# A change to a kernel

A Trainium2 kernel in raw Bass. Each change is traced through the code before it is run; then its result is given, and at the end why.

## The inputs

From the reference program:

~~~python
D_MODEL = 2048
BATCH = 1
SEQ = 512
DEPTH = 1
GRID_W = 64
CTX_LEN = 256
N_HEADS = 16
QK_NOPE = 128
QK_ROPE = 64
V_DIM = 128
Q_LORA = 512
KV_LORA = 512
ROPE_THETA = 10000.0
N_FOURIER_GROUPS = 4
FOURIER_GROUP_DIM = 256
FOURIER_DIM = N_FOURIER_GROUPS * FOURIER_GROUP_DIM
KV_END = KV_LORA + QK_ROPE
IN_SPLITS = (KV_LORA, KV_END, KV_END + Q_LORA, KV_END + Q_LORA + FOURIER_DIM,
             KV_END + Q_LORA + FOURIER_DIM + D_MODEL)
IN_DIM = KV_END + Q_LORA + FOURIER_DIM + 2 * D_MODEL
PEER_HEADS = 8
N_KEYS = 128
N_EXPERTS = N_KEYS * N_KEYS
PEER_KEY_DIM = 256
PEER_HALF = PEER_KEY_DIM // 2
PEER_TOPK = 16
Q_BLOCK = 128
TOKEN_BLOCK = 128
DEEPNORM_ALPHA = (2.0 * DEPTH) ** 0.25
DEEPNORM_BETA = (8.0 * DEPTH) ** -0.25
EPS = 1e-6
kernel_name = 'hybrid_mla_fnet_peer_dit_block'
_drawn_inputs = setup_inputs
def setup_inputs(seed: int = 0) -> dict:
    key = jax.random.key(seed)
    ks = jax.random.split(key, 24)
    L, D = DEPTH, D_MODEL
    def nrm(k, shape, s):
        return jax.random.normal(k, shape, jnp.float32) * s
    return {
        'x': nrm(ks[0], (BATCH, SEQ, D), 1.0),
        'c': nrm(ks[1], (BATCH, D), 1.0),
        'ctx': nrm(ks[2], (BATCH, CTX_LEN, D), 1.0),
        'c_ctx': nrm(ks[3], (D,), 1.0),
        'w_mod': nrm(ks[4], (L, D, 6 * D), 0.5 * D ** -0.5),
        'b_mod': nrm(ks[5], (L, 6 * D), 0.01),
        'w_in': nrm(ks[6], (L, D, IN_DIM), D ** -0.5),
        'b_in': nrm(ks[7], (L, IN_DIM), 0.01),
        'q_norm_g': 1.0 + nrm(ks[8], (L, Q_LORA), 0.01),
        'w_uq': nrm(ks[9], (L, Q_LORA, N_HEADS * (QK_NOPE + QK_ROPE)), Q_LORA ** -0.5),
        'kv_norm_g': 1.0 + nrm(ks[10], (L, KV_LORA), 0.01),
        'w_ukv': nrm(ks[11], (L, KV_LORA, N_HEADS * (QK_NOPE + V_DIM)), KV_LORA ** -0.5),
        'w_o_mla': nrm(ks[12], (L, N_HEADS * V_DIM, D), (N_HEADS * V_DIM) ** -0.5),
        'w_fourier': nrm(ks[13], (L, FOURIER_DIM, D), FOURIER_DIM ** -0.5),
        'w_out': nrm(ks[14], (L, D, D), DEEPNORM_BETA * D ** -0.5),
        'ln1_g': 1.0 + nrm(ks[15], (L, D), 0.01),
        'ln1_b': nrm(ks[16], (L, D), 0.01),
        'peer_wq': nrm(ks[17], (L, D, PEER_HEADS * PEER_KEY_DIM), D ** -0.5),
        'peer_keys': nrm(ks[18], (L, PEER_HEADS, 2, N_KEYS, PEER_HALF), PEER_HALF ** -0.5),
        'peer_u': nrm(ks[19], (L, N_EXPERTS, D), D ** -0.5),
        'peer_v': nrm(ks[20], (L, N_EXPERTS, D), DEEPNORM_BETA * PEER_HEADS ** -0.5),
        'ln2_g': 1.0 + nrm(ks[21], (L, D), 0.01),
        'ln2_b': nrm(ks[22], (L, D), 0.01),
    }
def setup_inputs(seed=0):
    import zlib
    import numpy as np
    out = dict(_drawn_inputs(seed))
    spreads = {}
    factors = {'ctx': 8.0,
     'c_ctx': 6.689,
     'b_mod': 8.0,
     'b_in': 8.0,
     'q_norm_g': 8.0,
     'w_uq': 8.0,
     'kv_norm_g': 8.0,
     'ln1_g': 29.01,
     'ln1_b': 30.325,
     'ln2_g': 30.124,
     'ln2_b': 31.216,
     'peer_wq': 8.0,
     'peer_keys': 8.0,
     'peer_u': 8.0,
     'peer_v': 8.0}
    for name, (base, spread) in spreads.items():
        noise = np.random.default_rng([zlib.crc32(name.encode()), seed]).standard_normal(out[name].shape)
        drawn = base * np.exp(spread * noise) if base else spread * noise
        out[name] = __import__('jax').numpy.asarray(drawn.astype(out[name].dtype))
    for name, factor in factors.items():
        out[name] = (out[name] * factor).astype(out[name].dtype)
    return out
~~~

## The kernel

This version passes the check below. Parts that the changes do not touch are left out, as marked.

~~~python
import concourse.bass as bass
from concourse import mybir
import numpy as np
from contextlib import ExitStack
fp32 = mybir.dt.float32
f32r = mybir.dt.float32r
u32 = mybir.dt.uint32
ALU = mybir.AluOpType
ACT = mybir.ActivationFunctionType
AX = mybir.AxisListType
P = 128
D, T, TC = 2048, 512, 256
DC, TB, CB = D // P, T // P, TC // P
NKEY = T + TC
# ... lines 15 to 20 left out
PH, NK, TOPK = 8, 128, 16
# ... lines 22 to 36 left out
QD = D // 4
RI = 4
GROUPS = TD // 4
P1 = GROUPS // RI
LATE = P0 + P1
SLOTS = PH * TOPK
# ... lines 43 to 48 stand in the diff
KEPT = 8
RUNS = NK // KEPT
BANKS = (6, 7, 4, 5, 0, 1, 2, 3)
# ... lines 52 to 76 left out
class Tally:
# ... lines 78 to 82 left out
    def link(self, ins):
        self.inc(ins)
        self.eng.wait_ge(self.sem, self.at)
# ... lines 86 to 89 left out
def layer_kernel(nc, a, out):
    ctx = ExitStack()
    BASE = 16640
    def sb(name, kb, shape, dt=fp32):
        return nc.alloc_sbuf_tensor_at(name, shape, dt, offset=BASE + int(kb * 1024))
    def sem(name):
        return ctx.enter_context(nc.semaphore(name))
    with ctx:
        px_d = nc.dram_tensor("px_scratch", [FD // P + 2 * DC, P, T], fp32, kind="Internal").ap()
        x1_d = nc.dram_tensor("x1_scratch", [T, D], fp32, kind="Internal").ap()
        mod_d = nc.dram_tensor("mod_scratch", [2, D], fp32, kind="Internal").ap()
# ... lines 101 to 155 left out
        kTh, kTl = sb("kTh", 74, [P, 2, NKEY], f32r), sb("kTl", 80, [P, 2, NKEY], f32r)
# ... lines 157 to 177 left out
        g1row = sb("g1row", 120, [P, D])
        ytmp = [sb(f"ytmp{s}", 194 + 2 * s, [P, 512]) for s in range(2)]
        ln_g, ln_b = sb("ln_g", 88, [P, D]), sb("ln_b", 96, [P, D])
# ... lines 181 to 210 left out
        sidx = sb("sidx", 7, [P, SLOTS], u32)
        sw = sb("sw", 7.5, [P, SLOTS])
        dots, scoef = sb("dots", 206, [P, SLOTS]), sb("scoef", 206.5, [P, SLOTS])
# ... lines 214 to 224 left out
        ring_e = [sb(f"ring_e{k}", 64 + 8 * k, [P, D]) for k in range(2)]
        ring = [sb(f"ring{k}", (168, 176, 184, 56)[k], [P, D]) for k in range(4)]
# ... lines 227 to 230 left out
        col = [sb(f"col{p}", (139, 145, 151, 157, 163, 79, 85, 203)[p], [P, 2, TD], f32r) for p in range(KEPT)]
        vDh = [sb(f"vDh{s}", (88, 8)[s], [P, 2, HALF], f32r) for s in range(2)]
# ... lines 233 to 238 stand in the diff
        affc = [sb(f"affc{s}", 5.5 + s, [P, TC]) for s in range(2)]
        ps = ctx.enter_context(nc.psum_tensor("ps", [P, 4096], fp32))
        pp = [ps[:, 1024 * k:1024 * k + 1024] for k in range(4)]
        h2tok = ps[:, 0:D]
        raw_q = praw_q[:, :, :].rearrange("p c (h n) -> p c h n", h=2)
        q_parts = [(raw_q[:, :, :, 0:NOPE], 0, 2 * NOPE), (raw_q[:, :, :, NOPE:QK], 2 * NOPE, 2 * QK)]
        pb = [pp[k // 2][:, 512 * (k % 2):512 * (k % 2) + 512] for k in range(8)]
# ... lines 246 to 255 left out
        w_hi, w_lo, w_used, w_out_ = sem("w_hi"), sem("w_lo"), sem("w_used"), sem("w_out_done")
# ... lines 257 to 266 left out
        pj_done, pj_hi, pj_lo, rope_set = sem("pj_done"), sem("pj_hi"), sem("pj_lo"), sem("rope_set")
        s_done, rope_mid, mx_set, nmx_set, exp_done, inv_set, prob_set = (
            sem(n) for n in ("s_done", "rope_mid", "mx_set", "nmx_set", "exp_done", "inv_set", "prob_set"))
        p_turned, pT_hi, pT_lo, pv_done, o_set = (
            sem(n) for n in ("p_turned", "pT_hi", "pT_lo", "pv_done", "o_set"))
# ... lines 272 to 290 left out
        ring_used = sem("ring_used")
# ... lines 292 to 295 left out
        u_turned, u_hi, u_lo, a_done, gelu_set = (sem(n) for n in ("u_turned", "u_hi", "u_lo", "a_done", "gelu_set"))
# ... lines 297 to 309 left out
        NPX = 49
        FIRST_ST = 9
        MG1 = 16
        MU = 2 * MG1
        WB = NPX + 4 * DC
# ... lines 315 to 321 stand in the diff
        def coef_at(n):
            g, k = n // (2 * KEPT), n % (2 * KEPT)
            if g == 0 and k < KEPT:
                return k
            if n >= NK - 4 or not (k < 4 or k >= 12):
                return None
# ... lines 328 to 334 stand in the diff
                sp.dma_start(vrows[n0:n1, :], src).then_inc(vec_in, 16)
            row(V_C, V_CC, a["c"][0].rearrange("(r n) -> r n", n=P))
            row(V_CC, V_QG, a["c_ctx"].rearrange("(r n) -> r n", n=P))
# ... lines 338 to 347 left out
            def mod_group(g, s):
                if not isinstance(g, int) or g >= 2:
# ... lines 350 to 357 left out
            def px_block(b, s):
                if not isinstance(b, int) or b >= 2:
                    sp.wait_ge(w_lo, b - 1)
                if isinstance(b, int) and b == 4:
# ... lines 362 to 365 left out
                at = b * P if isinstance(b, int) and b < 4 else (b - 5) * P + C_CQ
# ... lines 367 to 385 left out
            sp.wait_ge(w_lo, NPX)
# ... lines 387 to 397 left out
            sp.wait_ge(pj_done, 10 * (HEADS // 2 - 1) + 3)
            sp.dma_start(dtraw[:, :, :, :], a["k_dft_t"].rearrange("w (b p) s -> p w b s", p=P)).then_inc(dft_in, 16)
            sp.dma_start(dcraw[:, :, :, :], a["k_dft_c"].rearrange("w (b p) c -> p w b c", p=P)).then_inc(dft_in, 16)
            for ss in st_done:
                sp.wait_ge(ss, 16 * ((NPX - FIRST_ST) // 2))
# ... lines 403 to 410 left out
            def merge_loads(m, s):
                sp.wait_ge(w_lo, 2 * m + NPX - 1)
                sp.dma_start(wraw[1][:, :, :], wo_v[:, :, bass.ts(m, P)]).then_inc(w_in_[1], 16)
                sp.wait_ge(w_lo, 2 * m + NPX)
# ... lines 415 to 432 left out
            sp.wait_ge(w_lo, NM)
# ... lines 434 to 442 left out
            sp.dma_start(g1row[:, :], mod_d[0:1, :].to_broadcast([P, D])).then_inc(res_in, 16)
# ... lines 444 to 446 left out
            sp.dma_start(ln_g[:, :], a["ln1_g"][0:1, :].to_broadcast([P, D])).then_inc(par_in, 16)
            sp.dma_start(ln_b[:, :], a["ln1_b"][0:1, :].to_broadcast([P, D])).then_inc(par_in, 16)
# ... lines 449 to 468 left out
            with sp.Fori(1, DC // 2) as i:
                for s in (1, 0):
                    sp.wait_ge(w_lo, 2 * i + NO - s)
# ... lines 472 to 484 left out
            def pre_store(i, s):
                sp.wait_ge(gelu_set, i + 1)
# ... lines 487 to 519 left out
            pre_load(LATE + 2, 0)
            pre_store(LATE - 1, 1)
            pre_load(LATE + 3, 1)
            pre_store(LATE, 0)
            for k in range(4):
                route_store(GROUPS, 1, k)
            with sp.Fori(LATE // 2 + 1, LATE // 2 + 3) as i:
# ... lines 527 to 529 left out
            def v_load(n):
                run, half, pair, p = place(n)
                if n >= 2:
                    sp.wait_ge(w_lo, WB + n - 1)
# ... lines 534 to 545 left out
            def x_load(b):
                if b == 0:
                    sp.wait_ge(ring_used, 2 * SLOTS)
# ... lines 549 to 560 left out
            with sp.Fori(LATE // 2 + 3, NK // 2 - 1) as i:
# ... lines 562 to 567 left out
            coef_loads(2)
            pre_store(NK - 1, 1)
            for n in range(3, NK):
# ... lines 571 to 583 stand in the diff
                if n == 16:
                    sp.wait_ge(x1_stored, 16 * TB)
                    sp.dma_start(ln2_g[:, :], a["ln2_g"][0:1, :].to_broadcast([P, D])).then_inc(fin_in, 16)
                    sp.dma_start(ln2_b[:, :], a["ln2_b"][0:1, :].to_broadcast([P, D])).then_inc(fin_in, 16)
# ... lines 588 to 591 left out
            for ss in st_done:
                sp.wait_ge(ss, 16 * ((NPX - FIRST_ST) // 2))
        def w_loaded(b):
            if isinstance(b, int):
# ... lines 596 to 598 left out
        def _(pool):
# ... lines 600 to 615 left out
            def unit(s, at):
                pool.wait_ge(mu_in[s], at)
                pool.tensor_tensor(mbuf[s][:, :, :], mbuf[s][:, :, :], silu[:, :, 0:1].to_broadcast([P, DC, P]),
                                   ALU.mult).then_inc(mu_prod, 1)
# ... lines 620 to 622 left out
            with pool.Fori(0, 16) as i:
                for s in range(2):
                    unit(s, 16 * i + 16)
                    store(2 * i + 8 + s, s)
            pool.wait_ge(pw_lo, 2)
            with pool.Fori(1, HEADS // 2) as p:
                pool.wait_ge(pw_hi, 2 * p + 1)
                for src, c0, c1 in q_parts:
                    ins = pool.tensor_tensor(pql[:, :, c0:c1].rearrange("p c (h n) -> p c h n", h=2), src,
                                             pqh[:, :, c0:c1].rearrange("p c (h n) -> p c h n", h=2).bitcast(fp32),
                                             ALU.subtract)
                ins.then_inc(pw_lo, 1)
# ... lines 635 to 641 stand in the diff
                pool.tensor_tensor(rstd[:, k:k + 1], vare[:, k:k + 1], mhalf[:, k:k + 1], ALU.pow).then_inc(rstd_set, 1)
            for n, k in enumerate(LN_ORDER):
# ... lines 644 to 648 left out
            with pool.Fori(0, DC // 2) as m:
                for s in (3, 4):
                    unit(s, 16 * m + 16)
# ... lines 652 to 658 left out
            def gather_early(k):
                if k >= 2:
                    pool.wait_ge(ring_used, k - 1)
                pool.indirect_dma_start(ring_e[k % 2][:, :], None, u_rows, bass.IndirectOffsetOnAxis(
                    ap=sidx[:, k:k + 1], axis=0)).then_inc(ring_in[k % 2], 16)
            def gather_u(k):
                n = k - EARLY
                if n >= 4:
                    pool.wait_ge(ring_used, k - 3)
                pool.indirect_dma_start(ring[n % 4][:, :], None, u_rows, bass.IndirectOffsetOnAxis(
                    ap=sidx[:, k:k + 1], axis=0)).then_inc(ring_in[n % 4], 16)
            def gather_v(k):
                n = LEFT + k
                pool.wait_ge(ring_used, SLOTS + k - 3)
                pool.indirect_dma_start(ring[n % 4][:, :], None, v_rows, bass.IndirectOffsetOnAxis(
# ... lines 674 to 686 left out
            with pool.Fori(P0 // 2, LATE // 2 + 1) as i:
# ... lines 688 to 691 left out
            for i in range(LATE + 2, NK):
                for k in range(rows_before(i), rows_before(i) + 1):
                    if k == EARLY + 3:
                        pool.wait_ge(r_stored[1], 64 * (TD // RT // 2) + 16)
                    gather_u(k)
                u_low(i, i % 2, 0)
# ... lines 698 to 703 stand in the diff
                inv_std(b, 12 + b)
        @block.scalar
        def _(act):
            ch = Tally(act, act_chain)
# ... lines 708 to 711 left out
            act.activation(swap[:, :], swap_f[:, :], ACT.Copy).then_inc(swap_set, 1)
            def mod_group(g, s):
                act.wait_ge(wm_used, g + 1)
                act.activation(modrow[:, bass.ts(g, 256)], pb[s][0:2, 0:256], ACT.Copy).then_inc(mod_set, 1)
# ... lines 716 to 719 left out
            for c in range(DC):
# ... lines 721 to 726 left out
                ch.inc(act.activation(affc[s][:, :], pb[2 + s][:, 0:TC], ACT.Identity,
                                      scale=modT[:, M_SC1 + c, 1:2], bias=modT[:, M_SH1 + c, 1:2]))
                act.wait_ge(act_chain, ch.at)
                act.activation(hxh[:, c, :], affx[s][:, :], ACT.Copy)
                act.activation(hch[:, c, :], affc[s][:, :], ACT.Copy).then_inc(h_hi, 1)
            def w_split(b, s, at, n=DC):
                act.wait_ge(w_in_[s], at)
                if not isinstance(b, int) or b >= 2:
                    act.wait_ge(w_used, b - 1)
                act.activation(wh[s][:, 0:n, :], wraw[s][:, 0:n, :], ACT.Copy).then_inc(w_hi, 1)
            def col_of(n):
                return vecT[:, bass.ds(n, 1)]
            def px_store(b, s, n, slot, func):
                act.wait_ge(w_used, b + 1)
                if not isinstance(n, int) or n >= 2:
# ... lines 742 to 746 left out
            for b in range(11):
# ... lines 748 to 760 left out
                if b == 4:
                    act.wait_ge(w_out_, 5)
                    act.wait_ge(vec_copied, 1)
                    act.activation(krh[:, :], kr[:, :], ACT.Copy).then_inc(kr_hi, 1)
                if b == 6:
                    act.wait_ge(kr_roped, 1)
                    act.activation(krh[:, :], kr[:, :], ACT.Copy).then_inc(kr_hi, 1)
                if b == 7:
                    for k in range(LC):
                        act.wait_ge(lora_scaled, k + 1)
                        act.activation(ckvh[:, k, :], ckv[:, k, :], ACT.Copy).then_inc(lora_hi, 1)
                if b == 10:
                    for k in range(LC):
                        act.wait_ge(lora_scaled, LC + k + 1)
                        act.activation(cqh[:, k, :], cq[:, k, :], ACT.Copy).then_inc(lora_hi, 1)
# ... lines 776 to 786 left out
            def pair_split(p, which):
                act.wait_ge(pw_in, 32 * p + 32)
                if which == 0:
                    for src, c0, c1 in q_parts:
                        ins = act.activation(pqh[:, :, c0:c1].rearrange("p c (h n) -> p c h n", h=2), src, ACT.Copy)
                    ins.then_inc(pw_hi, 1)
                else:
                    act.activation(pkh[:, :, :], praw_kv[:, :, :], ACT.Copy).then_inc(pw_hi, 1)
            def tile_hi(p, n, dst, src):
                act.wait_ge(pj_done, 10 * p + n + 1)
                act.activation(dst, src, ACT.Copy).then_inc(pj_hi, 1)
            def f_high(g):
                for cb in range(2):
                    act.wait_ge(f_turned, 2 * g + cb + 1)
                    act.activation(fh[:, :, P * cb:P * cb + P], pb[cb][:, :].rearrange("p (b c) -> p b c", b=TB),
                                   ACT.Copy).then_inc(f_hi, 1)
            def g_high(g, n):
                act.wait_ge(g_done, 4 * g + n + 1)
                act.activation(gh[:, n % 2, n // 2, :], pb[2 + n][:, :], ACT.Copy).then_inc(g_hi, 1)
            def y_high(g):
                for k in range(2):
                    act.wait_ge(y_done, 2 * g + k + 1)
                    act.activation(yh[:, 2 * g + k, :], pb[6 + k][:, :], ACT.Copy).then_inc(y_hi, 1)
            def queries(p, after0=None, after1=None, after2=None):
                tile_hi(p, 0, qrh[:, :], pb[5][:, :])
                if after0:
                    after0()
                tile_hi(p, 1, qh[:, 0, :], pb[0][:, :])
                if after1:
                    after1()
                tile_hi(p, 2, qh[:, 1, :], pb[1][:, :])
# ... lines 818 to 820 left out
                act.wait_ge(pj_done, 10 * p + 4)
                act.activation(qrh[0:ROPE, :], rt[0][0:ROPE, :], ACT.Copy)
                act.activation(qrl[ROPE:P, :], rt[0][ROPE:P, :], ACT.Copy).then_inc(pj_hi, 1)
# ... lines 824 to 830 stand in the diff
                    if n % 4 == 0 and (n > 0 or not isinstance(p, int) or p > 0):
                        act.wait_ge(pv_done, 2 * p + n // 4)
                    act.activation(pTh[:, :, P * (n % 4):P * (n % 4) + P],
                                   pp[3][:, 0:NKEY].rearrange("p (k t) -> p k t", k=KB), ACT.Copy).then_inc(pT_hi, 1)
                def keep_out(h):
                    act.wait_ge(pv_done, 2 * p + h + 1)
                    act.activation(oT[:, bass.ds(2 * p + h, 1), :].rearrange("p a t -> p (a t)"), pb[4 + h][:, :],
                                   ACT.Copy).then_inc(o_set, 1)
                def weigh(n):
                    act.wait_ge(nmx_set, 8 * p + n + 1)
                    if n >= 2 or not isinstance(p, int) or p > 0:
# ... lines 842 to 847 left out
                for n in range(6):
# ... lines 849 to 851 left out
                    if n in (1, 3, 5):
                        v = n // 2
                        tile_hi(p, 7 + v, vh[:, 2 * v:2 * v + 2, :, :],
                                B[(7 + v) % 2][:, :].rearrange("p (b h d) -> p b h d", b=2, h=2))
                    if n == 2 and not last:
                        pair_split(p + 1, 0)
                act.wait_ge(pj_done, 10 * p + 10)
                if last:
                    act.wait_ge(dft_in, 32)
                    for w in range(2):
                        ins = act.activation(dth[:, w, :, :], dtraw[:, w, :, :], ACT.Copy)
# ... lines 863 to 867 left out
                if last:
# ... lines 869 to 873 left out
                    act.activation(dch[:, :, :, :], dcraw[:, :, :, :], ACT.Copy).then_inc(dft_hi, 1)
# ... lines 875 to 878 left out
            act.wait_ge(w_used, NPX)
            pair_split(0, 0)
            pair_split(0, 1)
            for ss in st_done:
                act.wait_ge(ss, 16 * ((NPX - FIRST_ST) // 2))
# ... lines 884 to 888 left out
            def split_out(c):
                act.activation(oh[:, 4 * c:4 * c + 4, :], oT[:, 4 * c:4 * c + 4, :], ACT.Copy).then_inc(o_hi, 1)
# ... lines 891 to 899 left out
            act.wait_ge(o_set, HEADS)
# ... lines 901 to 915 left out
            def out_high(u):
                act.wait_ge(o_in[u % 4], 16 * (O0[u % 4] + u // 4) + 16)
                act.activation(ohi[u % 4][:, :, :], oraw[u % 4][:, :, :], ACT.Copy).then_inc(w_hi, 1)
            out_high(0)
            act.wait_ge(w_used, NM)
            for c in range(4):
                act.wait_ge(merged_set, 4 * c + 4)
                act.activation(mh[:, 4 * c:4 * c + 4, :], merged[:, 4 * c:4 * c + 4, :], ACT.Copy).then_inc(m_hi, 1)
# ... lines 924 to 935 left out
            def q_split(b, s, at):
                act.wait_ge(w_in_[s], at)
                act.wait_ge(w_used, b - 1)
                act.activation(w2h[s][:, :, :], w2raw[s][:, :, :], ACT.Copy).then_inc(w_hi, 1)
# ... lines 940 to 943 left out
            for c in range(DC):
# ... lines 945 to 951 left out
                act.activation(h2h[:, c, :], aff2[c % 4][:, :], ACT.Copy).then_inc(h2_hi, 1)
            q_split(NO + 1, 0, 16 * 46 + 64)
            for k in range(4):
                act.wait_ge(keys_turned, k + 1)
                act.activation(keyh[:, 4 * k:4 * k + 4, :], pb[4 + k][:, :].rearrange("p (n k) -> p n k", n=4),
                               ACT.Copy).then_inc(key_hi, 1)
            def q_block(n, s):
# ... lines 959 to 961 left out
                act.activation(pq[0][s][:, :], pb[s][:, :], ACT.Copy).then_inc(pq_hi, 1)
            def keep_score(n, s):
                act.wait_ge(sc_done, n + 1)
                act.activation(score[:, :, bass.ds(n, 1), :].rearrange("p b a k -> p b (a k)"),
                               pb[2 + s][:, :].rearrange("p (b k) -> p b k", b=TB), ACT.Copy).then_inc(sc_set, 1)
# ... lines 967 to 981 left out
            def pre_hi(i, s, h):
                act.wait_ge(u_turned, 2 * i + h + 1)
                if not isinstance(i, int) or i >= 2:
                    act.wait_ge((u_half, a_done)[h], i - 1)
                act.activation(pTuh[s][:, 8 * h:8 * h + 8, :], pT[s][:, 8 * h:8 * h + 8, :], ACT.Copy).then_inc(u_hi, 1)
            def pre_gelu(i, s):
                act.wait_ge(a_done, i + 1)
                act.wait_ge(g_stored[s], 8 * (i - s) + 16)
                act.activation(act_g[s][:, :], pb[4 + s][:, 0:TD], ACT.Gelu).then_inc(gelu_set, 1)
# ... lines 991 to 1014 left out
            def keep_route(g, k, slot, q):
                act.wait_ge(r_done, g + 1)
                act.activation(route[slot][:, :, 4 * q:4 * q + 4].rearrange("p i t -> p t i"),
                               pb[k][:, :].rearrange("p (t i) -> p t i", t=4), ACT.Copy).then_inc(r_set, 1)
# ... lines 1019 to 1049 left out
            with act.Fori(LATE // 2, NK // 2 - 2) as i:
# ... lines 1051 to 1053 left out
            def down_v(n, s):
                act.wait_ge(v_in[s], 8 * (n - s) + 16)
                if not isinstance(n, int) or n >= 2:
                    act.wait_ge(w_used, WB + n - 1)
                act.activation(vDh[s][:, :, :], vraw[s][:, :, :], ACT.Copy).then_inc(w_hi, 1)
            def down_coef(c):
# ... lines 1060 to 1063 left out
                act.activation(coh[p][:, :, :], gel[c % 2][:, :, :], ACT.Copy).then_inc(co_hi, 1)
# ... lines 1065 to 1074 left out
            pre_hi(NK - 1, 1, 1)
            down_coef(1)
            pre_gelu(NK - 2, 0)
# ... lines 1078 to 1088 stand in the diff
            dve.wait_ge(vec_turned, 1)
            dve.tensor_copy(vecT[:, :], pb[4][:, 0:V_ROWS])
            dve.tensor_copy(bmodT[:, :], pb[5][:, 0:96]).then_inc(vec_copied, 1)
            dve.wait_ge(vec_copied, 1)
            dve.wait_ge(silu_exp, 1)
            ch.link(dve.tensor_scalar(silu_t[:, :], silu_t[:, :], 1.0, None, ALU.add))
            ch.link(dve.reciprocal(silu_t[:, :], silu_t[:, :]))
            for w in range(2):
                ins = dve.tensor_tensor(silu[:, :, w], vecT[:, DC * w:DC * w + DC], silu_t[:, DC * w:DC * w + DC], ALU.mult)
# ... lines 1098 to 1103 left out
            ch.link(ins)
            for n in range(len(tok)):
                ins = dve.bn_aggr(mv[:, n, :], stats[:, n, :, :].rearrange("p q s -> p (q s)"))
            ch.link(ins)
# ... lines 1108 to 1113 left out
            ch.link(dve.tensor_tensor(modT[:, 0:MU, :], pb[6][:, 0:2 * MU].rearrange("p (n w) -> p n w", w=2),
# ... lines 1115 to 1123 left out
            def w_split(b, s, n=DC):
                dve.wait_ge(w_hi, b + 1)
                dve.tensor_tensor(wl[s][:, 0:n, :], wraw[s][:, 0:n, :], wh[s][:, 0:n, :].bitcast(fp32),
                                  ALU.subtract).then_inc(w_lo, 1)
# ... lines 1128 to 1231 left out
            def pair_split(p, which):
                dve.wait_ge(pw_hi, 2 * p + which + 1)
                if which == 0:
                    for src, c0, c1 in q_parts:
                        ins = dve.tensor_tensor(pql[:, :, c0:c1].rearrange("p c (h n) -> p c h n", h=2), src,
# ... lines 1237 to 1241 left out
            def tile_lo(p, n, dst, src, hi, more=None):
                dve.wait_ge(pj_hi, 10 * p + n + 1)
                ins = dve.tensor_tensor(dst, src, hi.bitcast(fp32), ALU.subtract)
                if more is not None:
                    ins = more()
                ins.then_inc(pj_lo, 1)
            def rope_part(p):
                tile_lo(p, 0, qrl[:, :], pb[5][:, :], qrh[:, :],
                        lambda: dve.tensor_tensor(rt[0][:, :], pb[5][:, :], rot[:, 0, :], ALU.mult))
            def queries(p, after0=None, after1=None, after2=None):
# ... lines 1252 to 1254 left out
                tile_lo(p, 1, ql[:, 0, :], pb[0][:, :], qh[:, 0, :])
                if after1:
                    after1()
                tile_lo(p, 2, ql[:, 1, :], pb[1][:, :], qh[:, 1, :])
                if after2:
                    after2()
                dve.wait_ge(pj_done, 10 * p + 4)
# ... lines 1262 to 1266 left out
                dve.tensor_tensor(qrl[0:ROPE, :], rt[0][ROPE:P, :], qrl[ROPE:P, :].bitcast(fp32),
                                  ALU.subtract).then_inc(pj_lo, 1)
# ... lines 1269 to 1275 stand in the diff
                    dve.reduce_max(rmx[:, n:n + 1], pp[n % 2][:, 0:NKEY], AX.X).then_inc(mx_set, 1)
                    dve.wait_ge(mx_set, 8 * p + n + 1)
# ... lines 1278 to 1292 left out
                for n in range(6):
# ... lines 1294 to 1298 left out
                    if n in (1, 3, 5):
                        v = n // 2
                        tile_lo(p, 7 + v, vl[:, 2 * v:2 * v + 2, :, :],
                                B[(7 + v) % 2][:, :].rearrange("p (b h d) -> p b h d", b=2, h=2),
# ... lines 1303 to 1323 left out
            for ss in st_done:
                dve.wait_ge(ss, 16 * ((NPX - FIRST_ST) // 2))
# ... lines 1326 to 1357 left out
            def out_low(u):
                dve.wait_ge(w_hi, NM + u + 1)
                lo(olo[u % 4][:, :, :], oraw[u % 4][:, :, :], ohi[u % 4][:, :, :]).then_inc(w_lo, 1)
            def merge(m, s, last=False):
                mod_reduce(m + 32, 2, s)
                dve.wait_ge(w_lo, 2 * m + NPX + 2)
                dve.wait_ge(gate_in[s], 16 * (m - s) + 32)
                dve.wait_ge(w_used, 2 * m + NPX + 1)
# ... lines 1366 to 1370 left out
                dve.wait_ge(w_used, 2 * m + NPX + 2)
                dve.tensor_tensor(mt[1][:, :], pb[0][:, :], gate[s][:, 1, :], ALU.mult).then_inc(w_out_, 1)
                dve.wait_ge(w_out_, 2 * m + NPX + 2)
# ... lines 1374 to 1452 left out
            def q_split(b, s):
                dve.wait_ge(w_hi, b + 1)
                lo(w2l[s][:, :, :], w2raw[s][:, :, :], w2h[s][:, :, :]).then_inc(w_lo, 1)
# ... lines 1456 to 1516 left out
            def u_turn(i, s, h):
                c = slice(8 * h, 8 * h + 8)
                dve.wait_ge(u_in[s], 32 * (i - s) + 64)
                if not isinstance(i, int) or i >= 2:
                    dve.wait_ge((u_half, a_done)[h], i - 1)
# ... lines 1522 to 1529 left out
            def dot_early(k):
                dve.wait_ge(ring_in[k % 2], 16 * (k // 2) + 16)
                dve.scalar_tensor_tensor(out=ring_e[k % 2][:, :], in0=ring_e[k % 2][:, :], scalar=1.0, in1=h2tok,
                                         op0=ALU.mult, op1=ALU.mult, accum_out=dots[:, k:k + 1]).then_inc(ring_used, 1)
            def top_experts(b, i):
# ... lines 1535 to 1575 left out
                tk.link(dve.tensor_scalar(bpos[:, 1, :, :], besti[:, :, :], 15, None, ALU.bitwise_and))
                dve.tensor_copy(smalls[:, 0, :], best[:, :, 0])
                tk.link(dve.tensor_copy(bposf[:, :, :, :], bpos[:, :, :, :]))
                dve.tensor_tensor(best[:, :, :], best[:, :, :], smalls[:, 0, :].unsqueeze(2).to_broadcast([P, PH, TOPK]),
                                  ALU.subtract).then_inc(tk_diff, 1)
                for w in range(2):
                    turn(14 + 3 * w)
                    tk.link(dve.tensor_tensor(
# ... lines 1584 to 1588 left out
                    tk.link(dve.tensor_tensor(pv, pv, tf[:, w].unsqueeze(2).to_broadcast([P, PH, TOPK, TOPK]), ALU.mult))
                    turn(16 + 3 * w)
                    tk.link(dve.tensor_reduce(chosen[:, w, :], pick[:, :, :], AX.X, ALU.add))
                dve.wait_ge(tk_exp, b + 1)
                tk.link(dve.tensor_reduce(smalls[:, 1, :], best[:, :, :], AX.X, ALU.add))
                tk.link(dve.reciprocal(smalls[:, 2, :], smalls[:, 1, :]))
                tk.link(dve.tensor_tensor(chosen[:, 2, :].rearrange("p (h k) -> p h k", h=PH), best[:, :, :],
# ... lines 1596 to 1600 left out
            dve.tensor_copy(sw[:, :], chosen[:, 2, :]).then_inc(tk_chosen, 1)
# ... lines 1602 to 1608 left out
            def one_hots(g, s, both=True):
                if not isinstance(g, int) or g >= 2:
# ... lines 1611 to 1625 left out
            route_block(P0 + 1, 1, 4)
            with dve.Fori(1, P1 // 2) as r:
                for s in range(2):
# ... lines 1629 to 1638 stand in the diff
                dve.wait_ge(co_in[s], 32 * (c // 2) + 32)
                dve.tensor_tensor(gel[s][:, :, :], gel[s][:, :, :], wt[s][:, :, :], ALU.mult).then_inc(co_set, 1)
            def down_v_lo(n):
                s = n % 2
                dve.wait_ge(w_hi, WB + n + 1)
                lo(vDl[s][:, :, :], vraw[s][:, :, :], vDh[s][:, :, :]).then_inc(w_lo, 1)
# ... lines 1645 to 1648 left out
            for i in range(LATE, NK):
# ... lines 1650 to 1662 left out
                for k in range(rows_before(i), rows_before(i + 1)):
                    dot(k)
            def axpy(k):
                at = LEFT + k
                g, t = ring[at % 4][:, :], acc[:, 0, :]
                dve.wait_ge(ring_in[at % 4], ring_count(at))
                if k == 0:
                    dve.tensor_scalar(t, g, scoef[:, 0:1], None, ALU.mult).then_inc(ring_used, 1)
                else:
                    dve.wait_ge(ring_used, SLOTS + k)
                    dve.scalar_tensor_tensor(out=t, in0=g, scalar=scoef[:, k:k + 1], in1=t, op0=ALU.mult,
                                             op1=ALU.add).then_inc(ring_used, 1)
# ... lines 1675 to 1685 left out
            def gate_rows(b):
                ch.link(dve.tensor_tensor(acc[:, b, :], acc[:, b, :], g2row[:, :], ALU.mult))
            def residual(b):
                dve.wait_ge(x_back[b % 2], 16 * (b // 2) + 16)
                ch.link(dve.scalar_tensor_tensor(out=acc[:, b, :], in0=xfin[b][:, :], scalar=ALPHA, in1=acc[:, b, :],
# ... lines 1691 to 1697 left out
            def last_sum(b):
                c = slice(HALF, D)
                dve.wait_ge(half_out, TILES * (RUNS - 1) + 2 * b)
                ch.link(dve.tensor_tensor(acc[:, b, c], acc[:, b, c], last[b % 2][:, :], ALU.add))
            def half_stats(half, b):
                for q in range(2 * half, 2 * half + 2):
                    ins = dve.bn_stats(stats[:, b, q, :], acc[:, b, 512 * q:512 * q + 512])
                ch.link(ins)
            def spread(b):
                ch.link(dve.bn_aggr(mv[:, b, :], stats[:, b, :, :].rearrange("p q s -> p (q s)")))
                dve.tensor_scalar(vare[:, b:b + 1], mv[:, b, 1:2], EPS, None, ALU.add).then_inc(var_set, 1)
            def last_norm(b):
                t = acc[:, b, :]
                ch.link(dve.scalar_tensor_tensor(out=t, in0=t, scalar=mv[:, b, 0:1], in1=ln2_g[:, :], op0=ALU.subtract,
                                                 op1=ALU.mult))
                dve.wait_ge(rstd_set, 12 + b)
# ... lines 1714 to 1722 stand in the diff
                if run > 0 and p == 1:
                    for j in range(TILES):
# ... lines 1725 to 1730 left out
                if c is not None:
                    if c == KEPT - 1:
                        for ss in g_stored:
# ... lines 1734 to 1740 stand in the diff
                    dve.wait_ge(g2_in, 16)
                    gate_rows(0)
# ... lines 1743 to 1768 left out
        def _(pe):
# ... lines 1770 to 1773 left out
            def mod_group(g, s, i):
                pe.wait_ge(wm_in[s], 16 * i + 16)
                if not isinstance(g, int) or g >= 2:
# ... lines 1777 to 1800 left out
            def px_block(b, s, context=False):
                pe.wait_ge(w_lo, b + 1)
# ... lines 1803 to 1865 left out
            def rope_part(p):
                pe.wait_ge(pw_lo, 2 * p + 1)
                tile(p, 0, T, lambda c: (pqh[:, c, 2 * NOPE:], pql[:, c, 2 * NOPE:], cqh[:, c, :], cql[:, c, :]),
                     pb[5][:, :]).then_inc(pj_done, 1)
            def query_part(p, h):
                cols = slice(NOPE * h, NOPE * h + NOPE)
                tile(p, 1 + h, T, lambda c: (pqh[:, c, cols], pql[:, c, cols], cqh[:, c, :], cql[:, c, :]),
                     pb[h][:, :]).then_inc(pj_done, 1)
            def swap_part(p):
                pe.wait_ge(pj_lo, 10 * p + 2)
                pe.matmul(pb[0][:, :], swap[:, :], qrh[:, :], start=True, stop=False)
                pe.matmul(pb[0][:, :], swap[:, :], qrl[:, :], start=False, stop=True).then_inc(pj_done, 1)
# ... lines 1878 to 1911 left out
                    mm.then_inc(y_done, 1)
            def key_part(p, h):
# ... lines 1914 to 1924 stand in the diff
                    mm = tile(p, 6, TC, lambda c: (pkh[:, c, cols], pkl[:, c, cols], ckvh[:, c, T:NKEY], ckvl[:, c, T:NKEY]),
                              B[0][:, TC * h:TC * h + TC])
                mm.then_inc(pj_done, 1)
                def value_rows(kb):
# ... lines 1929 to 1933 left out
                    for c in range(LC):
                        o = B[(7 + v) % 2][:, 256 * k:256 * k + 256]
# ... lines 1936 to 1938 left out
                    if k == 1:
                        mm.then_inc(pj_done, 1)
                def scores(n):
                    h, b = n // 4, n % 4
                    if n >= 2 or not isinstance(p, int) or p > 0:
# ... lines 1944 to 1946 left out
                    for k0, k1 in ((0, T), (T, NKEY)):
                        o = pp[n % 2][:, k0:k1]
                        mm3(pe, o, qh[:, h, t], ql[:, h, t], kTh[:, h, k0:k1], kTl[:, h, k0:k1], True, False)
# ... lines 1950 to 1952 left out
                def turn(n):
                    pe.wait_ge(prob_set, 8 * p + n + 1)
                    if n >= 1 or not isinstance(p, int) or p > 0:
# ... lines 1956 to 1959 left out
                def values(h):
                    pe.wait_ge(pT_lo, 8 * p + 4 * h + 4)
                    pe.wait_ge(pj_lo, 10 * p + 10)
                    for k in range(KB):
# ... lines 1964 to 1969 stand in the diff
                for n in range(1, 6):
                    value_rows(n)
# ... lines 1972 to 1995 left out
                if not last:
                    swap_part(p + 1)
                    pe.wait_ge(o_set, 2 * p + 1)
# ... lines 1999 to 2002 left out
            pe.wait_ge(w_out_, NPX)
# ... lines 2004 to 2011 left out
            pe.wait_ge(o_set, HEADS)
# ... lines 2013 to 2026 left out
            def merge(m, s, at, first=False):
                pe.wait_ge(w_lo, 2 * m + NPX + 1)
                pe.wait_ge(w_out_, 2 * m + NPX - 1)
# ... lines 2030 to 2038 left out
                pe.wait_ge(w_lo, 2 * m + NPX + 2)
                pe.wait_ge(w_out_, 2 * m + NPX)
# ... lines 2041 to 2055 left out
            for g in range(3):
                if g == 2:
                    pe.wait_ge(w_out_, NM + 4)
                for k in range(4):
                    pe.wait_ge(w_lo, NM + 4 * g + k + 1)
# ... lines 2061 to 2068 left out
            for b in range(TB):
                pe.wait_ge(w_out_, NM + 5 + b)
                for k in range(4):
                    pe.wait_ge(w_lo, NM + 12 + k + 1)
# ... lines 2073 to 2087 left out
            def q_block(n, s, first=False):
                pe.wait_ge(w_lo, n + NO + 1)
# ... lines 2090 to 2134 left out
            def pre_quarter(i, s, q):
                if q == 0 and (not isinstance(i, int) or i >= 2):
                    pe.wait_ge(gelu_set, i - 1)
# ... lines 2138 to 2142 left out
                if q % 2 == 1:
                    mm.then_inc((u_half, a_done)[q // 2], 1)
# ... lines 2145 to 2168 left out
            def routing(g, s, made):
# ... lines 2170 to 2172 left out
                if not isinstance(g, int) or g >= 2:
# ... lines 2174 to 2187 left out
            with pe.Fori(LATE // 2, NK // 2 - 1) as i:
# ... lines 2189 to 2200 left out
            def down_unit(n):
                run, half, pair, p = place(n)
                pe.wait_ge(w_lo, WB + n + 1)
                if half == 0:
                    pe.wait_ge(co_lo, pair + 1)
                for j in range(TILES):
# ... lines 2207 to 2213 stand in the diff
                        pe.wait_ge(half_out, TILES * (run - 2) + 5 + j)
                    mm = down_tile(n, j)
# ... lines 2216 to 2228 left out
def kernel(**inputs):
# ... lines 2230 to 2241 left out
    out = nc.dram_tensor("out_0_dram", (1, T, D), _mybir.dt.float32, kind="ExternalOutput").ap()
# ... lines 2243 to 2245 left out
~~~

## The check

Each version is built for the chip and then run in the instruction-level simulator with its race detector on. The run must end, and the outputs must be finite and agree with the reference within bounds. A version can fail by a data race, a semaphore race, a deadlock, NaN or inf, wrong values, a read of memory that it has not written, or a refusal by the build. The simulator fills memory that was never written with NaN and refuses most reads of bytes that still belong to an earlier tile. The race detector takes semaphore waits and drains, with what follows from them, as order. Queue order serves between TensorE's matmuls and transposes, except in the row-tile case below; on another engine it does not order a compute instruction's write after an earlier compute instruction's read, whatever the distance. It also counts as data races, when nothing orders them, two engines on one PSUM bank and 32-partition quadrant, reads included; two matmuls from different row tiles of one tiling mode into one bank and quadrant; and two Pool instructions in which different Q7 cores both read or both write the same 16 partitions, the cores being counted from each operand's start partition. A wait on an engine's compute instruction covers its earlier compute instructions. Most reads of SBUF or PSUM bytes last written under another tensor's name are refused, padding included.

## Change 1, to the kernel above

~~~diff
--- before.py
+++ after.py
@@ -43,6 +43,8 @@
 EARLY_AT = (2, 4, 6, 8)
 EARLY = len(EARLY_AT) * DB
 LEFT = SLOTS - EARLY
+BEHIND = 20
+DOTS_UP = SLOTS - BEHIND
 PAIRS = NK // 2
 HALF = D // 2
 TILES = DB * 2
@@ -233,6 +235,7 @@
         vDl = [sb(f"vDl{s}", (192, 16)[s], [P, 2, HALF], f32r) for s in range(2)]
         ln2_g, ln2_b = sb("ln2_g_b", 24, [P, D]), sb("ln2_b_b", 32, [P, D])
         g2row = sb("g2row", 96, [P, D])
+        h2keep = sb("h2keep", 96, [P, D])
         acc = sb("acc", 104, [P, TB, D])
         xfin = [sb(f"xfin{b}", (168, 176, 184, 56)[b], [P, D]) for b in range(TB)]
         last = [sb(f"last{s}", 40 + 4 * s, [P, HALF]) for s in range(2)]
@@ -315,7 +318,7 @@
         SS = QK ** -0.5
         def rows_before(i):
             n = max(0, i - LATE - 2)
-            return EARLY + min(3 * n, (LEFT - 3) * n // (NK - LATE - 2) + 3)
+            return EARLY + min(3 * n, (DOTS_UP - EARLY - 3) * n // (NK - LATE - 2) + 3)
         def place(n):
             run = n // KEPT
             return run, run % 2, run // 2 * KEPT + n % KEPT, n % KEPT
@@ -328,7 +331,9 @@
             return KEPT * g + (k + 4 if k < 4 else k - 12 + KEPT)
         def rows_added(n):
             spare = [(2.35 if coef_at(m) is not None else 4.3) - (2.3 if m % KEPT == 1 and m > 1 else 0) for m in range(NK)]
-            return int(SLOTS * sum(spare[2:max(2, n)]) / sum(spare[2:NK - 8])) if n < NK - 8 else SLOTS
+            rows = BEHIND + SLOTS
+            return int(rows * sum(spare[2:max(2, n)]) / sum(spare[2:NK - 8])) if n < NK - 8 else rows
+        GELU_AT = 1 + min(n for n in range(2, NK) if rows_added(n + 1) >= BEHIND)
         @block.sync
         def _(sp):
             def row(n0, n1, src):
@@ -571,13 +576,14 @@
                 v_load(n)
                 if coef_at(n) is not None:
                     coef_loads(coef_at(n))
-                if n == 12:
+                if n == GELU_AT + 4:
                     sp.wait_ge(mu_set, 4)
                     sp.wait_ge(a_done, NK)
                     sp.dma_start(mod_d[1].rearrange("(c p) -> p c", p=P), modT[:, M_G2:M_G2 + DC, 0],
                                  allow_slow_non_contiguous=True).then_inc(mod_kept, 16)
-                if n == 14:
+                if n == GELU_AT + 6:
                     sp.wait_ge(mod_kept, 32)
+                    sp.wait_ge(ring_used, SLOTS)
                     sp.dma_start(g2row[:, :], mod_d[1:2, :].to_broadcast([P, D])).then_inc(g2_in, 16)
                 if n >= NK - 6 and n < NK - 2:
                     x_load(n - NK + 6)
@@ -635,7 +641,9 @@
                 pool.wait_ge(pw_hi, 2 * p + 2)
                 pool.tensor_tensor(pkl[:, :, :], praw_kv[:, :, :], pkh[:, :, :].bitcast(fp32),
                                    ALU.subtract).then_inc(pw_lo, 1)
-            with pool.Fori(0, DC) as m:
+            unit(2, 16)
+            with pool.Fori(1, DC) as m:
+                pool.wait_ge(w_lo, 2 * m + NPX + 1)
                 unit(2, 16 * m + 16)
             def inv_std(k, n):
                 pool.wait_ge(var_set, n)
@@ -698,6 +706,8 @@
                 for k in range(rows_before(i) + 1, rows_before(i + 1)):
                     gather_u(k)
                 u_low(i, i % 2, 1)
+            for k in range(DOTS_UP, SLOTS):
+                gather_u(k)
             for k in range(SLOTS):
                 gather_v(k)
             for b in range(TB):
@@ -824,7 +834,7 @@
             def attention_pair(p, last=False):
                 B = (pb[4], pb[5])
                 for h in range(2):
-                    tile_hi(p, 4 + h, kTh[:, h, 0:T], B[h][:, :])
+                    tile_hi(p, 4 + h, kTh[:, h, 0:T], (pb[4], pb[2])[h][:, :])
                 tile_hi(p, 6, kTh[:, :, T:NKEY], B[0][:, :].rearrange("p (h t) -> p h t", h=2))
                 def turned_hi(n):
                     act.wait_ge(p_turned, 8 * p + n + 1)
@@ -1078,11 +1088,13 @@
             pre_gelu(NK - 1, 1)
             act.wait_ge(a_done, NK)
             down_v(1, 1)
-            act.wait_ge(ring_used, SLOTS)
-            act.activation(scoef[:, :], dots[:, :], ACT.Gelu).then_inc(gelu_set, 1)
+            act.activation(h2keep[:, :], h2tok, ACT.Copy).then_inc(gelu_set, 1)
             act.wait_ge(u_lo, 2 * NK)
             for n in range(2, NK):
                 down_unit(n)
+                if n == GELU_AT:
+                    act.wait_ge(ring_used, SLOTS)
+                    act.activation(scoef[:, :], dots[:, :], ACT.Gelu).then_inc(gelu_set, 1)
         @block.vector
         def _(dve):
             ch = Tally(dve, dve_chain)
@@ -1269,7 +1281,7 @@
             def attention_pair(p, last=False):
                 B = (pb[4], pb[5])
                 for h in range(2):
-                    tile_lo(p, 4 + h, kTl[:, h, 0:T], B[h][:, :], kTh[:, h, 0:T])
+                    tile_lo(p, 4 + h, kTl[:, h, 0:T], (pb[4], pb[2])[h][:, :], kTh[:, h, 0:T])
                 tile_lo(p, 6, kTl[:, :, T:NKEY], B[0][:, :].rearrange("p (h t) -> p h t", h=2), kTh[:, :, T:NKEY])
                 def row_max(n):
                     dve.wait_ge(s_done, 8 * p + n + 1)
@@ -1629,10 +1641,10 @@
                     route_block(2 * r + P0 + s, s, 8 * r + 4 * s)
             def ring_count(n):
                 return 16 * (n // 4) + 16 + (8 * EARLY if n % 4 < 2 else 0)
-            def dot(k):
+            def dot(k, rows=h2tok):
                 n = k - EARLY
                 dve.wait_ge(ring_in[n % 4], ring_count(n))
-                dve.scalar_tensor_tensor(out=ring[n % 4][:, :], in0=ring[n % 4][:, :], scalar=1.0, in1=h2tok, op0=ALU.mult,
+                dve.scalar_tensor_tensor(out=ring[n % 4][:, :], in0=ring[n % 4][:, :], scalar=1.0, in1=rows, op0=ALU.mult,
                                          op1=ALU.mult, accum_out=dots[:, k:k + 1]).then_inc(ring_used, 1)
             def down_coef(c):
                 s = c % 2
@@ -1714,9 +1726,8 @@
                 dve.scalar_tensor_tensor(out=t, in0=t, scalar=rstd[:, b:b + 1], in1=ln2_b[:, :], op0=ALU.mult,
                                          op1=ALU.add).then_inc(fin_set, 1)
             down_v_lo(1)
+            dve.wait_ge(a_done, NK)
             dve.wait_ge(gelu_set, NK + 1)
-            ch.link(dve.tensor_tensor(scoef[:, :], scoef[:, :], sw[:, :], ALU.mult))
-            dve.wait_ge(a_done, NK)
             for n in range(2, NK):
                 run, half, pair, p = place(n)
                 c = coef_at(n)
@@ -1734,7 +1745,13 @@
                             dve.wait_ge(ss, 8 * NK + 16)
                     down_coef_lo(c)
                 for k in range(rows_added(n), rows_added(n + 1)):
-                    axpy(k)
+                    if k < BEHIND:
+                        dot(DOTS_UP + k, h2keep[:, :])
+                    else:
+                        if k == BEHIND:
+                            dve.wait_ge(gelu_set, NK + 2)
+                            ch.link(dve.tensor_tensor(scoef[:, :], scoef[:, :], sw[:, :], ALU.mult))
+                        axpy(k - BEHIND)
                 if n == NK - 7:
                     dve.wait_ge(ring_used, 2 * SLOTS)
                     dve.wait_ge(half_out, TILES * (RUNS - 1))
@@ -1914,11 +1931,9 @@
                 cols = slice(256 * h, 256 * h + NOPE)
                 pe.wait_ge(pw_lo, 2 * p + 2)
                 tile(p, 4 + h, T, lambda c: (pkh[:, c, cols], pkl[:, c, cols], ckvh[:, c, 0:T], ckvl[:, c, 0:T]),
-                     pb[4 + h][:, :]).then_inc(pj_done, 1)
+                     (pb[4], pb[2])[h][:, :]).then_inc(pj_done, 1)
             def attention_pair(p, last=False):
                 B = (pb[4], pb[5])
-                if not isinstance(p, int) or p > 0:
-                    pe.wait_ge(o_set, 2 * p)
                 key_part(p, 1)
                 for h in range(2):
                     cols = slice(256 * h, 256 * h + NOPE)
@@ -1964,6 +1979,8 @@
                         mm = mm3(pe, pb[4 + h][:, :], vh[:, k, h, :], vl[:, k, h, :], pTh[:, k, :], pTl[:, k, :],
                                  k == 0, k == KB - 1)
                     mm.then_inc(pv_done, 1)
+                if not isinstance(p, int) or p > 0:
+                    pe.wait_ge(o_set, 2 * p)
                 value_rows(0)
                 pe.wait_ge(pj_lo, 10 * p + 7)
                 scores(0)
@@ -2207,7 +2224,8 @@
                     if p == 0 and run == 0 and 2 <= j < 4:
                         pe.wait_ge(gelu_set, NK - 3 + j)
                     if p == 0 and run == 0 and j == 4:
-                        pe.wait_ge(ring_used, SLOTS)
+                        pe.wait_ge(ring_used, DOTS_UP)
+                        pe.wait_ge(gelu_set, NK + 1)
                     if p == 0 and run >= 1 and j >= 2:
                         pe.wait_ge(half_out, TILES * (run - 1) + j - 1)
                     if p == 0 and run >= 2 and j < 2:
~~~

### Trace

1. Diff order.
- Constants: `BEHIND = 20`, `DOTS_UP = SLOTS - BEHIND` = 108, with SLOTS = 8·16 = 128.
- `h2keep` is new, at 96 KiB, 8 KiB, the same bytes as `g2row`.
- `rows_before` now ends at DOTS_UP. `rows_added` spreads 148 rows. `GELU_AT` is new.
- SP: the `mod_d[1]` store and `g2row` load move to GELU_AT+4 and +6, with an added `ring_used` wait.
- Pool: `unit(2, ...)` is peeled, with a `w_lo` wait. After the u loop come 20 more `gather_u`.
- ACT: key tile 5 is read from bank 2. `h2keep` is copied from `h2tok` (banks 0-3), giving gelu_set NK+1. The scoef Gelu moves to unit GELU_AT.
- DVE: tile 5 comes from bank 2, `dot` takes `rows`, the `a_done` and `gelu_set` waits are regrouped, and 20 dots plus the scoef product move into the down loop.
- PE: tile 5 goes to bank 2 and the `o_set` 2p wait moves below. The j == 4 wait becomes ring_used DOTS_UP plus gelu_set NK+1.

2. `h2keep` space. It covers 96..104 KiB. `vDh[0]` covers 88..96 and `acc` starts at 104, so neither overlaps. It shares bytes with `g2row`. SP writes `g2row` after `sp.wait_ge(ring_used, SLOTS)`, which means all 128 dots, so every read of `h2keep` is over. ACT writes `h2keep` and DVE reads it after `gelu_set, NK + 1`. Later `g2row` reads follow `g2_in`. The name order is sound.

3. `rows_before` at the end. At i = NK, n = NK-LATE-2, so the second term is (108-EARLY-3)+3 = 108-EARLY. The passing code needed 3n to reach LEFT, which is larger, so the first term does not bind. The total is 108. At i = NK-1 the second term is floor((105-EARLY)·(n-1)/n)+3, which is at most 107-EARLY. So at least `dot(107)` stands in DVE's last iteration i = NK-1. Pool gathers EARLY..107 in the loop and 108..127 after it, the rows before them being `gather_early`'s, so no row is missed or repeated.

4. Who reads banks 0-3 around the copy? `h2tok = ps[:, 0:D]` is 2048 fp32, exactly banks 0-3. DVE's `dot` reads it as `in1`. The new ACT line is `act.activation(h2keep[:, :], h2tok, ACT.Copy)`, which reads the same four banks on all partitions. Two engines reading one bank and quadrant must be ordered; the Trainium skill's PSUM page counts a ScalarE read with a VectorE read as a collision. Is the ACT read after `dot(107)`?

The last ACT waits in front of it are these:
- `down_coef(1)`, on products and loads made earlier.
- `pre_gelu(NK-2, 0)` and `pre_gelu(NK-1, 1)`, on `a_done` and `g_stored`.
- `act.wait_ge(a_done, NK)`.
- `down_v(1, 1)`, on `v_in[1]` only, since n = 1 skips the `w_used` wait.

The removed line `act.wait_ge(ring_used, SLOTS)` stood here and now comes only at GELU_AT, far later.

5. Does `a_done` = NK carry `dot(107)`? PE's last product needs u_hi, u_lo and u_turned of group NK-1. On Pool, `u_low(NK-1, 1, 1)` follows `gather_u(107)`, whose wait is `ring_used, k - 3` = 104, which covers dots 0..103 only. On DVE, `u_turn` work for NK-1 stands before the `for k in range(rows_before(i), rows_before(i + 1)): dot(k)` that closes the iteration, so it carries dots of earlier iterations and not `dot(107)`. PE's `pre_quarter` shows waits on `gelu_set` and no `ring_used`.

After `dot(107)` the next printed DVE increment is `down_v_lo(1)`, on w_lo. It waits for w_hi WB+2, ACT's own `down_v(1, 1)`, and ACT does not wait on it before the copy. The SP lines of `v_load(1)` are partly left out; a wait there on all 108 dots would close the gap. Nothing printed suggests it: `v_load` shows a `w_lo` wait only for n >= 2, and the ring bytes (168..192, 56..64) remain in use for gathers.

6. Does the reverse order exist? `dot(107)` waits only on `ring_in[...]` and not on `gelu_set`. The later dots do wait: `dve.wait_ge(a_done, NK)` and `dve.wait_ge(gelu_set, NK + 1)` come after `down_v_lo(1)`. So ACT's read and `dot(107)` on banks 0-3 have no order either way on the printed lines.

7. PE side. `BANKS = (6, 7, 4, 5, 0, 1, 2, 3)`: j = 4 is bank 0. PE waits ring_used 108 and gelu_set NK+1, so both DVE's h2tok reads and ACT's copy end before PE overwrites. The two readers are each ordered with PE, but not with each other.

8. Late dots and Gelu. Spare sums: n = 2..7 gives 14.1, 8..11 gives 14.9, 12..15 gives 9.4, 16..19 gives 7.1, total 45.5; n = 20 adds 4.3. The whole is about 350, so 20 rows need about 48 and GELU_AT is about 21. DVE may wait `gelu_set, NK + 2` inside n = 20 while ACT makes it after unit 21. ACT's unit 21 needs w_used WB+20 and v_in, which need w_lo WB+20, i.e. DVE's unit 19. `coef_at(21)` has k = 5, so it is None. No cycle appears. `gather_u(k)` waits k-3, met by dot k-4, and `ring_count` goes on by n // 4.

9. SP at GELU_AT+6 waits for ring_used 128; DVE reaches it by unit 20, whose loads are already issued. No cycle.

10. Attention. Bank 2 belongs to `pp[1]`, used by odd scores. The previous pair's score 7 is read by row_max and weigh. `values(1)` waits for `pT_lo` 8p+8, which follows both. Its PE call position is left out, but the pair's products must precede its end. Bank 5 is next written by `value_rows(0)`, after the moved `o_set` 2p. Tile 6 goes to bank 4, and the preceding pair's tail waits o_set 2p+1. `scores(1)` into bank 2 comes after `pj_lo` 10p+7, so tile 5 has been read. The body of `tile` is left out.

11. Pool `w_lo` 2m+NPX+1. `merge` on DVE starts with `mod_reduce(m + 32, ...)`, but then waits w_lo 2m+NPX+2 with no printed split between, so those splits appear to come before it. The call lines are left out and no cycle is shown.

12. Weighing. The copy of `h2tok` by ACT beside DVE's last `dot` before the down phase is the one unordered pair found. Steps 8 to 11 closed or rest on unseen lines. The forecast is a PSUM bank conflict of ACT and DVE reads on banks 0-3, reported as a data race.

Verdict before the run: it fails with a data race (chance of passing: 17 in 100).

### Result

The version failed with a data race.

~~~text
PsumBankConflict: PSUM bank conflict (core 0): Activation READ(ps) and the earlier DVE READ(ps) both use PSUM bank 0, partitions 0-31, and nothing orders them: the earlier instruction is DVE instruction #2298 and engine Activation is only synchronized with DVE instructions through #2294.
Prior Instruction I-10137 : DVE TensorScalarPtr wait:S[ring_in3]>=384 out=[dt.float32@ring3_240_set:[[2048, 128], [1, 2048]], dt.float32@dots_215_set+107:[[128, 128], [1, 1]]] in=[dt.float32@ring3_240_set:[[2048, 128], [1, 2048]], 1, dt.float32@ps_set:[[4096, 128], [1, 2048]]] op0=AluOpType.mult reverse0=False op1=AluOpType.mult reverse1=False apply_transpose=False is_tensor_scalar_addr=False is_scalar_tensor_tensor=True is_tensor_tensor_scan=False negate_second_output=False  update:S[ring_used]++1
Current Instruction I-6380 : ACT Activation out=[dt.float32@h2keep_270_set:[[2048, 128], [1, 2048]]] in=[dt.float32@ps_set:[[4096, 128], [1, 2048]], 0, 1, 0] func=ActivationFunctionType.Copy  update:S[gelu_set]++1
~~~

## Trying a fix

Steps 4 to 6 found it: DVE #2298 is `dot(107)`, writing `dots+107` from `ps`; ACT's `h2keep` copy is ordered only through #2294. The removed `ring_used` wait supplied this edge. The copy needs `DOTS_UP`; `SLOTS` would deadlock, since dots 108 to 127 wait for the copy.

~~~diff
--- before.py
+++ after.py
@@ -1089,4 +1089,5 @@
             act.wait_ge(a_done, NK)
             down_v(1, 1)
+            act.wait_ge(ring_used, DOTS_UP)
             act.activation(h2keep[:, :], h2tok, ACT.Copy).then_inc(gelu_set, 1)
             act.wait_ge(u_lo, 2 * NK)
~~~

The 108th `ring_used` increment is `dot(107)`, so all earlier DVE reads of banks 0 to 3 precede the copy. `dot(108)`, the first dot that waits for `gelu_set` NK + 1, is not among the 108 counted, so the new wait neither races with a later increment nor closes a cycle. The attention and merge changes lie before the failure. What remains is the down phase: the late Gelu near unit 21, and 96 to 104 KiB, whose previous users are partly left out. A pass is likely. Chance of passing: 82 in 100.

The patched version passed the check.

The run confirms that the wait cures the conflict and that the change's remaining hunks pass with it in the simulator; no run tested a hunk alone, and the patched version was not run on a chip. The patch keeps the whole change, with all 20 late dots. It gives up only the overlap of the copy with the dots up to 107, which the two bank readers may not have anyway. The printed lines show no second place to mend.

## Why change 1 failed

The deciding rule is in the check's text and on the Trainium skill's PSUM page: two engines on one bank and quadrant must be ordered, reads included.

In the passing kernel ACT read only `dots` at this place, after `act.wait_ge(ring_used, SLOTS)`, and PE's `ring_used` wait guarded the banks. The change put a bank read where that wait had stood.

The skill page measured a ScalarE read with a VectorE read raising `PSUM_COLLISION` and mostly returning wrong data, so a chip is harmed if the two overlap. No chip run shows the overlap here.

The trace in hindsight. The forecast was right, with the real cause. Steps 4 to 6 decided it: the copy reads banks 0-3, `a_done` does not carry dot 107, and no reverse wait exists.

Step 8 has one slip: "DVE may wait `gelu_set, NK + 2` inside n = 20". The spare total is 354.3, so `rows_added(20)` = 19, `rows_added(21)` = 20 and `rows_added(22)` = 22. Row 20, which carries the wait, falls in n = 21; n = 20 runs only row 19. `GELU_AT` = 21 stands.

The left-out `v_load` lines doubted in step 5 are settled: the message shows no ordering through them. Steps 10 and 11 rested partly on left-out lines. The patched version keeps those edits and passes in the simulator.

To carry over. When a change adds a PSUM access by one engine, check that every access by another engine to the same bank and quadrant, read or write, is ordered either before it or after it. Where the change also moves a semaphore wait later, check that the waits still standing cover the other engine's last access and not just its earlier work.
